# Two-layer trunk: gated recurrence, attention, product-key experts and gated embeddings

A Trainium2 kernel in Tile, and a series of changes to it. Each change is traced through the code, then its result is given.

The hidden state stays in SBUF as eight [128, 256] tiles, while most weights stream through the three-slot pools `raws` and `halves`, are split into a high and a low part, and are multiplied by the three matmuls of `mm3` into PSUM. `peer` routes every position through eight heads of 16 experts, keeps 128 × 256 activations per partition in `A`, and multiplies them by gates. Gates of the first 176 positions are summed in DRAM in `self.G[l]` by accumulating indirect DMAs from the GpSimd queue; those of the other 80 positions are built by one-hot matmuls from `hots`. Tile's tracking of reads and writes places the semaphore waits. Among the scatters into `self.G[l]`, `declare_no_dep` frees those that cannot meet and the edges of `follow` order those that can.

## The inputs

The reference program's inputs, by name, type and shape:

~~~text
x: float32 [1, 256, 1024]
p: float32 [2, 1, 256, 256]
norm_mix: float32 [2, 1024]
a_w_in: float32 [1, 1024, 2048]
a_conv_w: float32 [1, 4, 1024]
a_conv_b: float32 [1, 1024]
a_w_r: float32 [1, 8, 128, 128]
a_w_i: float32 [1, 8, 128, 128]
a_b_r: float32 [1, 1024]
a_b_i: float32 [1, 1024]
a_lambda: float32 [1, 1024]
a_w_out: float32 [1, 1024, 1024]
kv_norm: float32 [1024]
w_kv: float32 [1024, 2048]
b_w_q: float32 [1, 1024, 1024]
b_w_o: float32 [1, 1024, 1024]
norm_ffn: float32 [2, 1024]
peer_w_q: float32 [2, 1024, 2048]
peer_sub_keys: float32 [2, 8, 2, 128, 128]
peer_u: float32 [2, 16384, 1024]
peer_v: float32 [2, 16384, 1024]
norm_ple: float32 [2, 1024]
ple_w_gate: float32 [2, 1024, 1024]
ple_w_proj: float32 [2, 256, 1024]
final_norm: float32 [1024]
~~~

## The kernel

This version passes the check below.

~~~python
from contextlib import ExitStack
import concourse.bass as bass
import concourse.tile as tile
from concourse import mybir
from concourse._compat import with_exitstack
from concourse.masks import make_identity
F32 = mybir.dt.float32
F32R = mybir.dt.float32r
BF16 = mybir.dt.bfloat16
I32 = mybir.dt.int32
U32 = mybir.dt.uint32
AF = mybir.ActivationFunctionType
ALU = mybir.AluOpType
AX = mybir.AxisListType
PSUM = bass.MemoryType.PSUM
DRAM = bass.MemoryType.DRAM
P = 128
D = 1024
C = D // P
T = 256
DEPTH = 2
NK = 128
K = 16
HEADS = 8
NG, NJ = 6, 8
X = NG * NJ
TS = P + X
LATE = 3
QT = 4
NQ = (T - TS) // QT
PIECES = 16
EPS = 1e-6
LOWEST = -3.0e38
MASKED = -1.0e30
VECS = ["norm_mix0", "norm_mix1", "conv_w0", "conv_w1", "conv_w2", "conv_w3", "conv_b",
        "b_r", "b_i", "lam", "kv_norm", "norm_ffn0", "norm_ffn1", "norm_ple0", "norm_ple1",
        "final_norm"]
class Columns:
    def __init__(self, tiles):
        self.tiles = tiles
    def __getitem__(self, key):
        n = D // len(self.tiles)
        k = key[1].start // n
        return self.tiles[k][:, key[1].start - k * n:key[1].stop - k * n]
class Trunk:
    def __init__(self, ctx, tc, a):
        self.ctx, self.tc, self.nc, self.a = ctx, tc, tc.nc, a
        nc = self.nc
        self.const = ctx.enter_context(tc.tile_pool(name="const", bufs=1))
        self.hid = ctx.enter_context(tc.tile_pool(name="hid", bufs=1))
        self.raws = ctx.enter_context(tc.tile_pool(name="raws", bufs=3))
        self.halves = ctx.enter_context(tc.tile_pool(name="halves", bufs=3))
        self.small = ctx.enter_context(tc.tile_pool(name="small", bufs=1))
        self.dram = ctx.enter_context(tc.tile_pool(name="dram", bufs=1, space=DRAM))
        self.ps_acc = ctx.enter_context(tc.tile_pool(name="ps_acc", bufs=1, space=PSUM))
        self.ps_lin = ctx.enter_context(tc.tile_pool(name="ps_lin", bufs=2, space=PSUM))
        self.ps_misc = ctx.enter_context(tc.tile_pool(name="ps_misc", bufs=2, space=PSUM))
        self.n = 0
        self.lows = []
        c = self.const
        self.vec = c.tile([P, len(VECS), C], F32, name="vec")
        self.h = self.row_of(self.hid, "h")
        nc.sync.dma_start(self.vec, a["vecs"])
        self.ready = {}
        self.asked, self.cleared = [0] * DEPTH, [0] * DEPTH
        self.head = ExitStack()
        pool = self.head.enter_context(tc.tile_pool(name="head", bufs=1, side="right", reuse_waits="tile"))
        raw = [pool.tile([P, D // 2], F32, name=f"raw{k}") for k in range(2)]
        half = [self.pair(pool, [P, D // 2], f"w{k}") for k in range(2)]
        for i in range(C):
            nc.sync.dma_start(self.h[i], a["xT"][:, i])
            if i in (1, 3):
                nc.sync.dma_start(raw[i // 2], a["w_in"][C, :, i // 2 * 512:(i // 2 + 1) * 512])
        for k in range(2):
            self.split(raw[k], *half[k])
        self.ready["w_in", C] = [Columns([half[0][x], half[1][x]]) for x in range(2)]
        self.ahead("w_in", C + 1)
        self.mean = c.tile([P, 1], F32, name="mean")
        nc.vector.memset(self.mean, 1.0 / D)
        self.eps = c.tile([P, 1], F32, name="eps")
        nc.vector.memset(self.eps, EPS)
        self.least = c.tile([P, 1], F32, name="least")
        nc.vector.memset(self.least, 1.3e-35)
        self.ident = c.tile([P, P], F32, name="ident")
        make_identity(nc, self.ident)
        self.iota = c.tile([P, K], BF16, name="iota")
        nc.gpsimd.iota(self.iota, pattern=[[1, K]], base=0, channel_multiplier=0,
                       allow_small_or_imprecise_dtypes=True)
        self.pos = c.tile([P, 1], F32, name="pos")
        nc.gpsimd.iota(self.pos, pattern=[[P, 1]], base=0, channel_multiplier=1,
                       allow_small_or_imprecise_dtypes=True)
        self.more = c.tile([P, X], F32, name="more")
        nc.gpsimd.iota(self.more, pattern=[[1, X]], base=P, channel_multiplier=0,
                       allow_small_or_imprecise_dtypes=True)
        self.ints = c.tile([P, NK], F32, name="ints")
        nc.gpsimd.iota(self.ints, pattern=[[1, NK]], base=0, channel_multiplier=0,
                       allow_small_or_imprecise_dtypes=True)
        self.zero = c.tile([P, 128], F32, name="zero")
        nc.vector.memset(self.zero, 0.0)
        self.G = [self.dram.tile([NK * NK * TS, 1], F32, name=f"G{l}") for l in range(DEPTH)]
        self.turned = [[self.dram.tile([P, X], dt, name=f"turned{k}{l}") for k, dt in enumerate((I32, F32))]
                       for l in range(DEPTH)]
    def row_of(self, pool, name):
        return [pool.tile([P, T], F32, name=f"{name}{i}") for i in range(C)]
    def uid(self, s):
        self.n += 1
        return f"{s}_{self.n}"
    def v(self, name, c):
        return self.vec[:, VECS.index(name), c:c + 1]
    def split(self, raw, hi, lo):
        self.copied = self.nc.scalar.copy(out=hi, in_=raw)
        self.lows.append(self.nc.vector.tensor_tensor(out=lo, in0=raw, in1=hi.bitcast(F32), op=ALU.subtract))
        return hi, lo
    def pair(self, pool, shape, tag, bufs=None):
        return [pool.tile(shape, F32R, tag=tag + k, name=self.uid(tag + k), bufs=bufs) for k in "HL"]
    def temp(self):
        return self.small.tile([P, T], F32, tag="temp", name=self.uid("temp"), bufs=2)
    def load(self, dst, src):
        with self.tc.issue_after(self.fetched.ins):
            self.nc.sync.dma_start(dst, src)
    def ahead(self, name, i, pool=None):
        self.ready[name, i] = self.fetch(name, i, pool)
    def fetch(self, name, i, pool=None):
        if (name, i) in self.ready:
            return self.ready.pop((name, i))
        raw = self.raws.tile([P, D], F32, tag="raw", name=self.uid("raw"))
        self.fetched = self.nc.sync.dma_start(raw, self.a[name][i])
        return self.split(raw, *self.pair(pool or self.halves, [P, D], "w"))
    def mm3(self, out, sH, sL, mH, mL, start, stop):
        mm = self.nc.tensor.matmul
        mm(out, lhsT=sH, rhs=mH, start=start, stop=False, skip_group_check=True)
        mm(out, lhsT=sH, rhs=mL, start=False, stop=False, skip_group_check=True)
        mm(out, lhsT=sL, rhs=mH, start=False, stop=stop, skip_group_check=True)
    def lin(self, name, i, xs, ps=None):
        wH, wL = self.fetch(name, i)
        if ps is None:
            ps = self.ps_lin.tile([P, T], F32, tag="lin", name=self.uid("lin"))
        for c in range(C):
            s = slice(c * P, (c + 1) * P)
            self.mm3(ps, wH[:, s], wL[:, s], xs[c][0], xs[c][1], c == 0, c == C - 1)
        return ps
    def lins(self, name, tiles, xs, ps=None, abreast=None):
        ps = ps or (lambda k: self.ps_lin.tile([P, T], F32, tag="lin", name=self.uid("lin")))
        n = abreast or 2
        first = [(self.fetch(name, i), ps(k)) for k, i in enumerate(tiles[:n])]
        for cs in ([c] for c in range(C)) if abreast else (range(C - 1), (C - 1,)):
            for (wH, wL), out in first:
                for c in cs:
                    s = slice(c * P, (c + 1) * P)
                    self.mm3(out, wH[:, s], wL[:, s], xs[c][0], xs[c][1], c == 0, c == C - 1)
        for _, out in first:
            yield out
        for k, i in enumerate(tiles[n:]):
            yield self.lin(name, i, xs, ps(k + n))
    def gain(self, pool, c, g, tag):
        hi, lo = self.pair(pool, [P, T], f"{tag}{c}")
        self.nc.scalar.activation(hi, self.h[c], AF.Copy, scale=self.v(g, c))
        self.lows.append(self.nc.vector.scalar_tensor_tensor(
            out=lo, in0=self.h[c], scalar=self.v(g, c), in1=hi.bitcast(F32), op0=ALU.mult, op1=ALU.subtract))
        return hi, lo
    def tally(self, pool, c, adder, tables=None):
        nc = self.nc
        if c == 0:
            self.tot = pool.tile([P, T], F32, tag="tot", name=self.uid("tot"))
        sq = pool.tile([P, T], F32, tag="sq", name=self.uid("sq"), bufs=2) if c else self.tot
        if c == C - 1:
            with self.tc.issue_after(tables.ins):
                tables = nc.scalar.preload_act_table_set("sqrt_and_others")
            with self.tc.issue_after(tables.ins):
                nc.scalar.activation(sq, self.h[c], AF.Square)
            adder = nc.vector
        else:
            nc.scalar.activation(sq, self.h[c], AF.Square)
        if c:
            adder.tensor_tensor(out=self.tot, in0=self.tot, in1=sq, op=ALU.add)
        if c < C - 1:
            return
        ps = self.ps_misc.tile([P, 512], F32, tag="misc", name=self.uid("ss"))
        for t in range(2):
            nc.tensor.matmul(ps[:, T + t:T + t + 1], lhsT=self.tot[:, t * P:(t + 1) * P], rhs=self.mean,
                             start=True, stop=True)
        r = self.small.tile([P, 2], F32, tag="r", name=self.uid("r"))
        self.sqrt = nc.scalar.activation(r, ps[:, T:T + 2], AF.Sqrt, bias=self.eps)
        nc.vector.reciprocal(r, r)
        for t in range(2):
            nc.tensor.matmul(ps[:, t * P:(t + 1) * P], lhsT=r[:, t:t + 1].to_broadcast([P, P]), rhs=self.ident,
                             start=True, stop=True)
        self.rstd = ps[:, :T], r
    def rstd_sb(self, pool):
        ps, r = self.rstd
        row = pool.tile([P, T], F32, tag="row", name=self.uid("row"))
        self.nc.scalar.copy(out=row, in_=ps)
        return row, r
    def add_h(self, c, ps):
        self.nc.vector.tensor_tensor(out=self.h[c], in0=self.h[c], in1=ps, op=ALU.add)
    def clear_some(self, l):
        self.asked[l] += 1
        if self.asked[l] % 3 and self.cleared[l] < PIECES:
            self.clear(l, self.cleared[l])
            self.cleared[l] += 1
    def clear(self, l, k):
        g = self.G[l].rearrange("(p k r f) one -> k p r (f one)", k=PIECES, p=NK, f=128)
        self.load(g[k], self.zero.unsqueeze(1).to_broadcast([P, NK * TS // PIECES // 128, 128]))
        assert NK * TS % (PIECES * 128) == 0
    def rglru(self):
        nc, a, tc = self.nc, self.a, self.tc
        V = nc.vector
        with ExitStack() as ph:
            pool = ph.enter_context(tc.tile_pool(name="lru", bufs=1, reuse_waits="tile"))
            gates = [pool.tile([P, 2, 2, P], F32, name=f"gates{i}") for i in range(C // 2)]
            G = nc.gpsimd
            lam = self.vec[:, VECS.index("lam"), :]
            tiny = lambda s: pool.tile([P, C], F32, name=self.uid(s))
            e, d, s, s2, acc, m = (tiny(k) for k in ("e", "d", "s", "s2", "acc", "m"))
            V.scalar_tensor_tensor(out=e, in0=lam, scalar=-1.0, in1=lam, op0=ALU.mult, op1=ALU.max)
            V.tensor_scalar(out=m, in0=lam, scalar1=-1.0, scalar2=0.0, op0=ALU.mult, op1=ALU.max)
            last = nc.scalar.activation(e, e, AF.Exp, scale=-1.0)
            xs = []
            for c in range(C):
                xs.append(self.gain(pool, c, "norm_mix0", "x"))
                self.tally(pool, c, V, last)
            row, _ = self.rstd_sb(pool)
            G.tensor_scalar(out=d, in0=e, scalar1=2.0, scalar2=None, op0=ALU.add)
            V.reciprocal(d, d)
            G.tensor_tensor(out=s, in0=e, in1=d, op=ALU.mult)
            G.tensor_tensor(out=s2, in0=s, in1=s, op=ALU.mult)
            G.tensor_scalar(out=acc, in0=s2, scalar1=1.0 / 21, scalar2=1.0 / 19, op0=ALU.mult, op1=ALU.add)
            for k in range(17, 0, -2):
                G.tensor_tensor(out=acc, in0=acc, in1=s2, op=ALU.mult)
                G.tensor_scalar(out=acc, in0=acc, scalar1=1.0 / k, scalar2=None, op0=ALU.add)
            G.tensor_tensor(out=acc, in0=acc, in1=s, op=ALU.mult)
            sp8, nsp8 = tiny("sp8"), tiny("nsp8")
            G.tensor_scalar(out=m, in0=m, scalar1=8.0, scalar2=None, op0=ALU.mult)
            G.tensor_scalar(out=acc, in0=acc, scalar1=16.0, scalar2=None, op0=ALU.mult)
            G.tensor_tensor(out=sp8, in0=acc, in1=m, op=ALU.add)
            G.tensor_scalar(out=nsp8, in0=sp8, scalar1=-1.0, scalar2=None, op0=ALU.mult)
            xc, rg, ig, av = (self.row_of(pool, k) for k in ("xc", "rg", "ig", "av"))
            spare = lambda k: self.ps_acc.tile([P, T], F32, tag=f"acc{k % 4}", name=self.uid("x"))
            lins = self.lins("w_in", range(C, 2 * C), xs, spare)
            for c in range(C):
                ps = next(lins)
                if c % 2 == 0:
                    if c + 1 < C:
                        self.ahead("w_in", C + c + 1)
                    self.load(gates[c // 2], a["w_gates"][c // 2])
                self.clear_some(0)
                o = xc[c]
                xb = pool.tile([P, T], F32, tag="xb", name=self.uid("xb"), bufs=2)
                V.tensor_tensor(out=xb, in0=ps, in1=row, op=ALU.mult)
                nc.scalar.activation(o, xb, AF.Identity, scale=self.v("conv_w3", c), bias=self.v("conv_b", c))
                for j in range(1, 4):
                    V.scalar_tensor_tensor(out=o[:, j:], in0=xb[:, :T - j], scalar=self.v(f"conv_w{3 - j}", c),
                                           in1=o[:, j:], op0=ALU.mult, op1=ALU.add)
                g = self.ps_misc.tile([P, 2, T], F32, tag="misc", name=self.uid("gate"))
                nc.tensor.matmul(g[:, 0], lhsT=gates[c // 2][:, c % 2, 0], rhs=o, start=True, stop=True)
                nc.tensor.matmul(g[:, 1], lhsT=gates[c // 2][:, c % 2, 1], rhs=o, start=True, stop=True)
                nc.scalar.activation(rg[c], g[:, 0], AF.Sigmoid, bias=self.v("b_r", c))
                last = nc.scalar.activation(ig[c], g[:, 1], AF.Sigmoid, bias=self.v("b_i", c))
            y = []
            for c in range(C):
                ps = self.lin("w_in", c, xs, self.ps_acc.tile([P, T], F32, tag=f"acc{c % 4}", name=self.uid("y")))
                self.clear_some(0)
                y.append(pool.tile([P, T], F32, name=f"y{c}"))
                V.tensor_tensor(out=y[c], in0=ps, in1=row, op=ALU.mult)
                r = rg[c]
                with tc.issue_after(last.ins):
                    nc.scalar.activation(av[c], r, AF.Exp, scale=nsp8[:, c:c + 1])
                    tanh = nc.scalar.activation(r, r, AF.Tanh, scale=sp8[:, c:c + 1])
                sq = pool.tile([P, T], F32, tag="asq", name=self.uid("asq"), bufs=2)
                G.tensor_tensor(out=sq, in0=av[c], in1=av[c], op=ALU.mult)
                V.scalar_tensor_tensor(out=r, in0=sq, scalar=1.0, in1=r, op0=ALU.add, op1=ALU.mult)
                G.tensor_tensor(out=ig[c], in0=ig[c], in1=xc[c], op=ALU.mult)
            for i in range(3):
                self.ahead("w_out", i, None if i else pool)
            for c in range(C):
                with tc.issue_after(tanh.ins):
                    sqrt = nc.scalar.activation(rg[c], rg[c], AF.Sqrt, bias=self.least)
            gs = []
            for c in range(-4, C):
                if c >= 0:
                    with tc.issue_after(sqrt.ins):
                        nc.scalar.activation(y[c], y[c], AF.Gelu_apprx_tanh)
                    V.tensor_tensor(out=y[c], in0=xc[c], in1=y[c], op=ALU.mult)
                    gs.append(self.split(y[c], *self.pair(pool, [P, T], f"g{c}")))
                k = c + 4
                if k < C:
                    (G if k >= 4 else V).tensor_tensor(out=ig[k], in0=ig[k], in1=rg[k], op=ALU.mult)
                    V.tensor_tensor_scan(out=xc[k], data0=av[k], data1=ig[k], initial=0.0,
                                         op0=ALU.mult, op1=ALU.add)
            split = self.copied
            self.head.close()
            self.before_peer()
            for c, ps in enumerate(self.lins("w_out", range(C), gs, spare, 3)):
                self.add_h(c, ps)
                self.x0.append(self.gain(self.first, c, "norm_ffn0", "x"))
                self.tally(self.first, c, G, split)
                self.clear_some(0)
            for i in range(2):
                self.ahead("w_q0", i)
    def attention(self):
        nc, a, V, tc = self.nc, self.a, self.nc.vector, self.tc
        with ExitStack() as ph:
            pool = ph.enter_context(tc.tile_pool(name="att", bufs=1, reuse_waits="tile"))
            work = ph.enter_context(tc.tile_pool(name="attw", bufs=2, reuse_waits="tile"))
            ntri = pool.tile([P, P], F32, name="ntri")
            nones = pool.tile([P, P], F32, name="nones")
            valid = pool.tile([P, P], F32, name="valid")
            hide = pool.tile([P, P], BF16, name="hide")
            identb = pool.tile([P, P], BF16, name="identb")
            make_identity(nc, identb)
            V.memset(nones, -1.0)
            nc.gpsimd.affine_select(out=ntri, in_=nones, pattern=[[-1, P]], compare_op=ALU.is_ge, fill=0.0,
                                    base=0, channel_multiplier=1)
            V.memset(valid, 1.0)
            nc.gpsimd.affine_select(out=valid, in_=valid, pattern=[[1, P]], compare_op=ALU.is_gt, fill=0.0,
                                    base=0, channel_multiplier=-1)
            V.tensor_scalar(out=hide, in0=valid, scalar1=-MASKED, scalar2=MASKED, op0=ALU.mult, op1=ALU.add)
            kT = self.row_of(pool, "kT")
            vv = pool.tile([P, 2, D], F32, name="vv")
            os = [self.pair(pool, [P, T], f"o{g}") for g in range(C)]
            xk = self.xk
            row, r = self.rstd_sb(pool)
            with tc.issue_after(self.sqrt.ins):
                tables = nc.scalar.preload_act_table_set("natural_log_exp_and_others")
            xq = []
            spare = lambda k: self.ps_acc.tile([P, T], F32, tag=f"acc{k % 4}", name=self.uid("k"))
            for c, ps in enumerate(self.lins("w_k", range(C), xk, spare)):
                self.clear_some(1)
                V.tensor_tensor(out=kT[c], in0=ps, in1=row, op=ALU.mult)
                xq.append(self.gain(pool, c, "norm_mix1", "xq"))
            acc = [self.ps_acc.tile([P, 512], F32, tag=f"acc{i}", name=self.uid("acc")) for i in range(4)]
            for c in range(C):
                wH, wL = self.fetch("w_v", c)
                self.clear_some(1)
                for i in range(4):
                    ts, ns = slice((i // 2) * P, (i // 2 + 1) * P), slice((i % 2) * 512, (i % 2 + 1) * 512)
                    self.mm3(acc[i], xk[c][0][:, ts], xk[c][1][:, ts], wH[:, ns], wL[:, ns], c == 0, c == C - 1)
            for i in range(2):
                self.ahead("w_qa", i)
            for i in range(4):
                nc.scalar.activation(vv[:, i // 2, (i % 2) * 512:(i % 2 + 1) * 512], acc[i], AF.Copy,
                                     scale=r[:, i // 2:i // 2 + 1])
            for g in range(C):
                ps = self.lin("w_qa", g, xq)
                self.clear_some(1)
                qT = work.tile([P, T], F32, tag="qT", name=self.uid("qT"))
                V.scalar_tensor_tensor(out=qT, in0=ps, scalar=0.125, in1=row, op0=ALU.mult, op1=ALU.mult)
                oT = self.temp()
                for j in range(2):
                    hs = slice(j * 64, (j + 1) * 64)
                    z = self.ps_misc.tile([P, 384], F32, tag="misc", name=self.uid("z"))
                    mm = nc.tensor.matmul
                    mm(z[:, :T], lhsT=kT[g][hs, :P], rhs=qT[hs, :], start=True, stop=False, skip_group_check=True)
                    mm(z[:, T:], lhsT=kT[g][hs, P:], rhs=qT[hs, P:], start=False, stop=False, skip_group_check=True)
                    sp = work.tile([P, 384], F32, tag="sp", name=self.uid("sp"))
                    nc.scalar.activation(sp, z, AF.Abs)
                    with tc.issue_after(tables.ins):
                        nc.scalar.activation(sp, sp, AF.Exp, scale=-1.0)
                        nc.scalar.activation(sp, sp, AF.Ln, bias=1.0)
                    V.scalar_tensor_tensor(out=sp, in0=z, scalar=0.0, in1=sp, op0=ALU.max, op1=ALU.add)
                    for b in (0, T):
                        V.tensor_tensor(out=sp[:, b:b + P], in0=sp[:, b:b + P], in1=valid, op=ALU.mult)
                    mm(z[:, :P], lhsT=identb, rhs=hide, start=False, stop=False, skip_group_check=True)
                    mm(z[:, T:], lhsT=identb, rhs=hide, start=False, stop=False, skip_group_check=True)
                    mm(z, lhsT=ntri, rhs=sp, start=False, stop=False, skip_group_check=True)
                    mm(z[:, P:T], lhsT=nones, rhs=sp[:, T:], start=False, stop=True, skip_group_check=True)
                    A = work.tile([P, 384], F32, tag="A", name=self.uid("A"))
                    exp = nc.scalar.activation(A, z, AF.Exp)
                    o = self.ps_acc.tile([P, 512], F32, tag=f"acc{j}", name=self.uid("o"))
                    cs = slice(g * P + j * 64, g * P + (j + 1) * 64)
                    mm(o[hs, :T], lhsT=vv[:, 0, cs], rhs=A[:, :T], start=True, stop=False, skip_group_check=True)
                    mm(o[hs, P:T], lhsT=vv[:, 1, cs], rhs=A[:, T:], start=False, stop=True, skip_group_check=True)
                    V.tensor_copy(out=oT[hs, :], in_=o[hs, :T])
                self.split(oT, *os[g])
            split = self.copied
            self.before_peer()
            for c, ps in enumerate(self.lins("w_o", range(C), os)):
                self.add_h(c, ps)
                self.x0.append(self.gain(self.first, c, "norm_ffn1", "x"))
                self.tally(self.first, c, nc.gpsimd, split)
                self.clear_some(1)
            for i in range(2):
                self.ahead("w_q1", i)
        self.side.close()
    def route(self, l, hd, pool, xs, r):
        nc, a, V = self.nc, self.a, self.nc.vector
        tl = lambda shape, dt, s, bufs=None: pool.tile(shape, dt, tag=s, name=self.uid(s), bufs=bufs)
        keys = tl([P, 2, NK], F32, "keys")
        self.load(keys, a[f"keys{l}"][:, 2 * hd:2 * hd + 2])
        ps_s = self.ps_acc.tile([P, 2, 2, NK], F32, tag=f"acc{hd % 4}", name=self.uid("ps_s"))
        if hd == 0:
            pss = list(self.lins(f"w_q{l}", range(2), xs))
        else:
            spare = lambda p: self.ps_acc.tile([P, T], F32, tag=f"acc{2 + p}", name=self.uid("q")) if hd == 1 else None
            pss = [self.lin(f"w_q{l}", 2 * hd + p, xs, spare(p)) for p in range(2)]
        for p in range(2):
            qT = self.small.tile([P, T], F32, tag="qT", name=self.uid("qT"), bufs=2)
            nc.scalar.copy(out=qT, in_=pss[p])
            for t in range(2):
                nc.tensor.matmul(ps_s[:, t, p], lhsT=qT[:, t * P:(t + 1) * P], rhs=keys[:, p],
                                 start=True, stop=True)
        S = ps_s
        sv, si = tl([P, 2, 2, K], F32, "sv"), tl([P, 2, 2, K], U32, "si")
        for t in range(2):
            for p in range(2):
                yield
                s, s2 = S[:, t, p], tl([P, NK], F32, "s2")
                V.max(out=sv[:, t, p, :8], in_=s)
                V.match_replace(out=s2, in_to_replace=sv[:, t, p, :8], in_values=s, imm_value=LOWEST)
                V.max(out=sv[:, t, p, 8:], in_=s2)
                V.max_index(out=si[:, t, p, :8], in_max=sv[:, t, p, :8], in_values=s)
                V.max_index(out=si[:, t, p, 8:], in_max=sv[:, t, p, 8:], in_values=s2)
        yield
        sif = tl([P, 2, 2, K], BF16, "sif")
        V.tensor_copy(out=sif, in_=si)
        cand, cand2 = tl([P, 2, 80], F32, "cand"), tl([P, 80], F32, "cand2")
        V.tensor_tensor(out=cand[:, :, :16], in0=sv[:, :, 1, :], in1=sv[:, :, 0, 0:1].to_broadcast([P, 2, 16]),
                        op=ALU.add)
        V.tensor_tensor(out=cand[:, :, 16:72].rearrange("p t (a b) -> p t a b", b=8),
                        in0=sv[:, :, 0, 1:8].unsqueeze(3).to_broadcast([P, 2, 7, 8]),
                        in1=sv[:, :, 1, 0:8].unsqueeze(2).to_broadcast([P, 2, 7, 8]), op=ALU.add)
        V.tensor_tensor(out=cand[:, :, 72:80], in0=sv[:, :, 0, 8:16],
                        in1=sv[:, :, 1, 0:1].to_broadcast([P, 2, 8]), op=ALU.add)
        cv, ci = tl([P, 2, K], F32, "cv"), tl([P, 2 * K], U32, "ci")
        for t in range(2):
            s = cand[:, t]
            V.max(out=cv[:, t, :8], in_=s)
            V.match_replace(out=cand2, in_to_replace=cv[:, t, :8], in_values=s, imm_value=LOWEST)
            V.max(out=cv[:, t, 8:], in_=cand2)
            V.max_index(out=ci[:, t * K:t * K + 8], in_max=cv[:, t, :8], in_values=s)
            V.max_index(out=ci[:, t * K + 8:(t + 1) * K], in_max=cv[:, t, 8:], in_values=cand2)
            if t == 0:
                yield
        yield
        gt, gs = tl([P, 2, K], F32, "gt"), tl([P, 2, 1], F32, "gs")
        V.tensor_tensor(out=gt, in0=cv, in1=cv[:, :, 0:1].to_broadcast([P, 2, K]), op=ALU.subtract)
        if r is not None:
            V.tensor_tensor(out=gt, in0=gt, in1=r.unsqueeze(2).to_broadcast([P, 2, K]), op=ALU.mult)
        nc.scalar.activation(gt, gt, AF.Exp)
        row, col = tl([P, 2 * K], U32, "row"), tl([P, 2 * K], U32, "col")
        V.tensor_scalar(out=row, in0=ci, scalar1=3, scalar2=None, op0=ALU.logical_shift_right)
        V.tensor_scalar(out=col, in0=ci, scalar1=7, scalar2=None, op0=ALU.bitwise_and)
        ab, tail, b8 = tl([P, 2 * K, 2], BF16, "ab"), tl([P, 2 * K], F32, "tail"), tl([P, 2 * K], F32, "b8")
        V.scalar_tensor_tensor(out=tail, in0=row, scalar=9.0, in1=col, op0=ALU.is_equal, op1=ALU.mult)
        V.tensor_scalar(out=b8, in0=row, scalar1=1.0, scalar2=8.0, op0=ALU.is_equal, op1=ALU.mult)
        V.tensor_scalar(out=ab[:, :, 0], in0=row, scalar1=-1.0, scalar2=0.0, op0=ALU.add, op1=ALU.max)
        V.tensor_tensor(out=ab[:, :, 0], in0=ab[:, :, 0], in1=tail, op=ALU.add)
        V.tensor_tensor(out=ab[:, :, 1], in0=col, in1=tail, op=ALU.subtract)
        V.tensor_tensor(out=ab[:, :, 1], in0=ab[:, :, 1], in1=b8, op=ALU.add)
        yield
        hot = tl([P, 4 * K, K], BF16, "hot")
        V.tensor_tensor(out=hot, in0=self.iota.unsqueeze(1).to_broadcast([P, 4 * K, K]),
                        in1=ab.rearrange("p k x -> p (k x)").unsqueeze(2).to_broadcast([P, 4 * K, K]),
                        op=ALU.is_equal)
        yield
        h4 = hot.rearrange("p (t k x) a -> p t k (x a)", t=2, x=2)
        V.tensor_tensor(out=h4, in0=h4,
                        in1=sif.rearrange("p t x a -> p t (x a)").unsqueeze(2).to_broadcast([P, 2, K, 2 * K]),
                        op=ALU.mult)
        yield
        ks = slice(hd * K, (hd + 1) * K)
        V.tensor_reduce(out=self.picks[:, :, ks].rearrange("p t k x -> p t (k x)"),
                        in_=hot.rearrange("p (t m) a -> p t m a", t=2), axis=AX.X, op=ALU.add)
        first, second = self.picks[:, 0, ks, 0], self.picks[:, 0, ks, 1]
        ef, ei = tl([P, K], F32, "ef"), self.places[:, ks]
        V.scalar_tensor_tensor(out=ef, in0=second, scalar=float(NK), in1=first, op0=ALU.mult, op1=ALU.add)
        V.tensor_scalar(out=ei, in0=ef, scalar1=float(TS), scalar2=self.pos, op0=ALU.mult, op1=ALU.add)
        V.tensor_reduce(out=gs, in_=gt, axis=AX.X, op=ALU.add)
        V.reciprocal(gs, gs)
        V.tensor_tensor(out=self.shares[:, :, ks], in0=gt, in1=gs.to_broadcast([P, 2, K]), op=ALU.mult)
        if hd < HEADS - LATE:
            self.scatter(l, hd)
        yield
    def scatter(self, l, hd):
        assert self.cleared[l] == PIECES
        mates = []
        for k in range(hd * K, (hd + 1) * K):
            i = self.nc.gpsimd.indirect_dma_start(
                out=self.G[l][:, :], out_offset=bass.IndirectOffsetOnAxis(ap=self.places[:, k:k + 1], axis=0),
                in_=self.shares[:, 0, k:k + 1], in_offset=None, compute_op=ALU.add)
            for q in mates:
                self.tc.declare_no_dep(i.ins, q.ins, reason="a head's experts are distinct")
            for q, _ in self.mores:
                self.tc.declare_no_dep(i.ins, q.ins, reason="other positions")
            for q in self.firsts[-K:]:
                self.follow(i, q)
            mates.append(i)
        self.firsts += mates
    def follow(self, i, q):
        self.tc.add_manual_dep(i.ins, q.ins.name, mybir.DependencyInfo(
            mybir.DependencyClass.Sync, mybir.DependencyReason.DATA), reason="the same positions")
    def scatter_more(self, l, hd):
        for g in range(NG):
            i = self.nc.gpsimd.indirect_dma_start(
                out=self.G[l][:, :], out_offset=bass.IndirectOffsetOnAxis(ap=self.place2[:, hd, g:g + 1], axis=0),
                in_=self.gate2[:, hd, g:g + 1], in_offset=None, compute_op=ALU.add)
            for q in self.firsts:
                self.tc.declare_no_dep(i.ins, q.ins, reason="other positions")
            for q, round in self.mores:
                if round != g:
                    self.tc.declare_no_dep(i.ins, q.ins, reason="other positions")
            if hd:
                self.follow(i, self.mores[-NG][0])
            self.mores.append((i, g))
    def turn_more(self, l, pool, turned):
        V = self.nc.vector
        place = pool.tile([P, X], I32, name=self.uid("tplace"))
        ef, gate = self.which[:, 1, :X], self.gate[:, 0, :X]
        V.scalar_tensor_tensor(out=ef, in0=self.which[:, 1, :X], scalar=float(NK), in1=self.which[:, 0, :X],
                               op0=ALU.mult, op1=ALU.add)
        V.scalar_tensor_tensor(out=place, in0=ef, scalar=float(TS), in1=self.more, op0=ALU.mult, op1=ALU.add)
        V.tensor_copy(out=gate, in_=turned[:, 2, :X])
        for src, via, dst in ((place, self.turned[l][0], self.place2), (gate, self.turned[l][1], self.gate2)):
            self.load(via[:, :], src)
            self.load(dst, via.rearrange("(h k) (j g) -> (k j) h g", h=HEADS, g=NG))
    def turn_picks(self, pool):
        nc, V = self.nc, self.nc.vector
        ps = self.ps_acc.tile([P, 3, P], F32, tag="acc3", name=self.uid("turn"))
        for i, src in enumerate((self.picks[:, 1, :, 0], self.picks[:, 1, :, 1], self.shares[:, 1])):
            nc.tensor.matmul(ps[:, i], lhsT=src, rhs=self.ident, start=True, stop=True)
        which = pool.tile([P, 2, P], F32, name=self.uid("which"))
        gate = pool.tile([P, 2, P], F32R, name=self.uid("gate"))
        nc.scalar.copy(out=which, in_=ps[:, :2])
        nc.scalar.copy(out=gate[:, 0, X:], in_=ps[:, 2, X:])
        V.tensor_tensor(out=gate[:, 1, X:], in0=ps[:, 2, X:], in1=gate[:, 0, X:].bitcast(F32), op=ALU.subtract)
        self.which, self.gate = which, gate.bitcast(F32)
        return ps
    def hots(self, pool, q):
        V = self.nc.vector
        ts = slice(X + q * QT, X + (q + 1) * QT)
        second = pool.tile([P, QT, NK], F32R, tag="second", name=self.uid("second"), bufs=2)
        V.tensor_tensor(out=second, in0=self.ints.unsqueeze(1).to_broadcast([P, QT, NK]),
                        in1=self.which[:, 1, ts].unsqueeze(2).to_broadcast([P, QT, NK]), op=ALU.is_equal)
        first = pool.tile([P, QT, 2, NK], F32R, tag="first", name=self.uid("first"), bufs=2)
        for j in range(QT):
            t = X + q * QT + j
            for x in range(2):
                V.tensor_scalar(out=first[:, j, x], in0=self.ints, scalar1=self.which[:, 0, t:t + 1],
                                scalar2=self.gate[:, x, t:t + 1], op0=ALU.is_equal, op1=ALU.mult)
        return second, first
    def bank_of_gates(self, q, hots, A, e):
        nc, V = self.nc, self.nc.vector
        second, first = hots
        ps = self.ps_acc.tile([P, QT, NK], F32, tag=f"acc{q % 4}", name=self.uid("gates"))
        for j in range(QT):
            for x in range(2):
                nc.tensor.matmul(ps[:, j], lhsT=second[:, j], rhs=first[:, j, x], start=j == 0 and x == 0,
                                 stop=x == 1, skip_group_check=True)
        ps = ps.rearrange("p j e -> p e j")
        ts = slice(TS + q * QT, TS + (q + 1) * QT)
        V.tensor_tensor(out=A[:, :e, ts], in0=A[:, :e, ts], in1=ps[:, :e], op=ALU.mult)
        nc.scalar.copy(out=A[:, e:, ts], in_=ps[:, e:])
    def before_peer(self):
        self.early_pool, self.first_pool = ExitStack(), ExitStack()
        self.early, self.first = (st.enter_context(self.tc.tile_pool(name=n, bufs=1, side="right", reuse_waits="tile"))
                                  for st, n in ((self.early_pool, "early"), (self.first_pool, "first")))
        self.x0 = []
    def peer(self, l):
        nc, a, V, tc = self.nc, self.a, self.nc.vector, self.tc
        NB, TAIL, NX = 4, 2, 2
        self.side = side = ExitStack()
        with ExitStack() as ph:
            ph.enter_context(self.early_pool)
            early = self.early
            with ExitStack() as up:
                pool = up.enter_context(tc.tile_pool(name="up", bufs=1, reuse_waits="tile"))
                self.picks = pool.tile([P, 2, HEADS * K, 2], F32, name=self.uid("picks"))
                self.shares = pool.tile([P, 2, HEADS * K], F32, name=self.uid("shares"))
                self.places = pool.tile([P, HEADS * K], I32, name=self.uid("places"))
                self.place2 = pool.tile([P, HEADS, NG], I32, name=self.uid("place2"))
                self.gate2 = pool.tile([P, HEADS, NG], F32, name=self.uid("gate2"))
                self.firsts, self.mores = [], []
                stage = up.enter_context(ExitStack())
                rt = stage.enter_context(tc.tile_pool(name="route", bufs=1, reuse_waits="tile"))
                with self.first_pool:
                    row, r = self.rstd
                    heads = [self.route(l, hd, rt, self.x0, r) for hd in range(NX)]
                    next(heads[0])
                    xs = []
                    for c in range(C):
                        x = self.temp()
                        V.scalar_tensor_tensor(out=x, in0=self.h[c], scalar=self.v(f"norm_ffn{l}", c),
                                               in1=row, op0=ALU.mult, op1=ALU.mult)
                        xs.append(self.split(x, *self.pair(pool, [P, T], f"x{c}")))
                    for hd in heads[1:]:
                        next(hd)
                acts = ph.enter_context(tc.tile_pool(name="acts", bufs=1, side="right", reuse_waits="tile"))
                A = acts.tile([P, NK, T], F32, name=self.uid("act"))
                while self.cleared[l] < PIECES:
                    self.clear_some(l)
                heads += [self.route(l, hd, rt, xs, None) for hd in range(NX, HEADS)]
                pieces = (hd for hd in heads for _ in hd)
                made, done, begun = [], 0, None
                for e in range(NK):
                    if begun is None and e >= 4:
                        for _ in range(2):
                            with tc.issue_after(self.lows[-1].ins):
                                if next(pieces, None) is None:
                                    begun = begun or e
                        if begun:
                            stage.close()
                            rt = stage.enter_context(tc.tile_pool(name="hots", bufs=1, reuse_waits="tile"))
                            with tc.issue_after(self.lows[-1].ins):
                                self.turn_more(l, rt, self.turn_picks(rt))
                            late = list(range(HEADS - LATE, HEADS))
                            for hd in range(HEADS):
                                if late:
                                    self.scatter(l, late.pop(0))
                                self.scatter_more(l, hd)
                    bank = self.ps_misc.tile([P, T], F32, tag="misc", name=self.uid("u")) if e % 4 > 1 else None
                    ps = self.lin(f"u{l}", e, xs, bank)
                    if begun:
                        with tc.issue_after(self.lows[-1].ins):
                            for hots in made:
                                self.bank_of_gates(NQ - 1 - done, hots, A, e)
                                done += 1
                            until = min(NQ, NQ * (e - begun + 1) // (NK - 3 - begun))
                            made = [self.hots(rt, NQ - 1 - q) for q in range(done, until)]
                    split = T - QT * done
                    if done:
                        g = rt.tile([P, T - TS], F32, tag="gelu", name=self.uid("gelu"), bufs=2)[:, :QT * done]
                        nc.scalar.activation(g, ps[:, split:], AF.Gelu_apprx_tanh)
                    gelu = nc.scalar.activation(A[:, e, :split], ps[:, :split], AF.Gelu_apprx_tanh)
                    if done:
                        V.tensor_tensor(out=A[:, e, split:], in0=g, in1=A[:, e, split:], op=ALU.mult)
                assert done == NQ
            acc = [self.ps_acc.tile([P, 2, T], F32, tag=f"acc{i}", name=self.uid("acc")) for i in range(4)]
            proj_pool = side.enter_context(tc.tile_pool(name="proj", bufs=1, reuse_waits="tile"))
            late = ph.enter_context(tc.tile_pool(name="late", bufs=3, reuse_waits="tile"))
            def gates(e):
                pool = late if e else early
                gt = pool.tile([P, NB, TS], F32, tag="gt", name=self.uid("gt"))
                self.load(gt, self.G[l].rearrange("(p e t) one -> p e (t one)", p=NK, t=TS)[:, e:e + NB])
                return gt
            ahead, tail = gates(0), []
            for e in range(NK):
                if e % NB == 0:
                    gt, ahead = ahead, gates(e + NB) if e + NB < NK else None
                gp = early if e < 2 else late
                with tc.issue_after(self.lows[-3].ins):
                    V.tensor_tensor(out=A[:, e, :TS], in0=A[:, e, :TS], in1=gt[:, e % NB], op=ALU.mult)
                wH, wL = self.split(A[:, e], *self.pair(gp, [P, T], "a", 2 if e < 2 else None))
                tail.append((e, self.fetch(f"v{l}", e), (wH, wL)))
                if NK - TAIL <= e < NK - 1:
                    continue
                for b in range(4):
                    for k, (vH, vL), (wH, wL) in tail:
                        for c in (2 * b, 2 * b + 1):
                            s = slice(c * P, (c + 1) * P)
                            self.mm3(acc[b][:, c % 2], vH[:, s], vL[:, s], wH, wL,
                                     k == 0 and c % 2 == 0, k == NK - 1)
                tail = []
        self.nextx = side.enter_context(tc.tile_pool(name="nextx", bufs=1, reuse_waits="tile"))
        self.xk, self.ys = [], []
        with ExitStack() as ph:
            pool = ph.enter_context(tc.tile_pool(name="ple", bufs=1, reuse_waits="tile"))
            proj = self.proj(l, proj_pool)
            for i in range(2):
                self.ahead(f"w_gate{l}", i)
            xs = []
            for c in range(C):
                self.add_h(c, acc[c // 2][:, c % 2])
                xs.append(self.gain(pool, c, f"norm_ple{l}", "x"))
                self.tally(pool, c, nc.gpsimd, gelu)
            row, _ = self.rstd_sb(pool)
            spare = lambda k: self.ps_acc.tile([P, T], F32, tag=f"acc{k % 4}", name=self.uid("gate"))
            lins = self.lins(f"w_gate{l}", range(C), xs, spare)
            gated = []
            helper = lambda c: V if c >= (C - 3 if l == DEPTH - 1 else C - 1) else nc.gpsimd
            for c in range(C + 1):
                if c < C:
                    g = pool.tile([P, T], F32, tag="gate", name=self.uid("gate"), bufs=3)
                    V.tensor_tensor(out=g, in0=next(lins), in1=row, op=ALU.mult)
                    sig = nc.scalar.activation(g, g, AF.Sigmoid)
                    gated.append(g)
                if c:
                    self.add_h(c - 1, gated[c - 1])
                    self.after_ple(l, c - 1)
                if c < C:
                    helper(c).tensor_tensor(out=g, in0=g, in1=proj[c], op=ALU.mult)
                if c:
                    self.tally(pool, c - 1, helper(c - 1), sig)
            if l == 0:
                for i in range(2):
                    self.ahead("w_k", i)
    def after_ple(self, l, c):
        if l == 0:
            self.xk.append(self.gain(self.nextx, c, "kv_norm", "xk"))
        else:
            y = self.nextx.tile([P, T], F32, name=f"y{c}")
            self.nc.vector.tensor_scalar(out=y, in0=self.h[c], scalar1=self.v("final_norm", c), scalar2=None,
                                         op0=ALU.mult)
            self.ys.append(y)
    def proj(self, l, pool):
        nc = self.nc
        raw = self.raws.tile([P, D], F32, tag="raw", name=self.uid("praw"))[:, :2 * T]
        self.load(raw, self.a["pT"][l])
        pH, pL = (x.rearrange("p (k t) -> p k t", k=2) for x in self.split(raw, *self.pair(pool, [P, 2 * T], "p")))
        ws = [self.fetch(f"w_proj{l}", k) for k in range(2)]
        proj = self.row_of(pool, "proj")
        for c in range(C):
            ps = self.ps_lin.tile([P, T], F32, tag="lin", name=self.uid("proj"))
            s = slice(c * P, (c + 1) * P)
            for k in range(2):
                self.mm3(ps, ws[k][0][:, s], ws[k][1][:, s], pH[:, k], pL[:, k], k == 0, k == 1)
            nc.scalar.copy(out=proj[c], in_=ps)
        return proj
    def finish(self):
        r, _ = self.rstd
        with self.tc.tile_pool(name="fin", bufs=1, reuse_waits="tile") as pool:
            for c in range(0, C, 2):
                y = pool.tile([P, 2, T], F32, name=f"y{c}")
                for k in range(2):
                    self.nc.vector.tensor_tensor(out=y[:, k], in0=self.ys[c + k], in1=r, op=ALU.mult)
                self.nc.sync.dma_start(self.a["out"][:, c:c + 2], y)
        self.side.close()
    def run(self):
        self.rglru()
        self.peer(0)
        self.attention()
        self.peer(1)
        self.finish()
@with_exitstack
def trunk(ctx, tc, a):
    Trunk(ctx, tc, a).run()
def layout(inputs):
    import numpy as np
    f = {k: np.asarray(v) for k, v in inputs.items()}
    def chunks(v):
        return v.reshape(C, P).T
    def tiles(w):
        k, n = w.shape
        t = w.reshape(k // P, P, n // P, P).transpose(2, 1, 0, 3)
        return np.ascontiguousarray(t).reshape(n // P, P, k)
    vec = {"norm_mix0": f["norm_mix"][0], "norm_mix1": f["norm_mix"][1], "conv_b": f["a_conv_b"][0],
           "b_r": f["a_b_r"][0], "b_i": f["a_b_i"][0], "lam": f["a_lambda"][0], "kv_norm": f["kv_norm"],
           "norm_ffn0": f["norm_ffn"][0], "norm_ffn1": f["norm_ffn"][1],
           "norm_ple0": f["norm_ple"][0], "norm_ple1": f["norm_ple"][1], "final_norm": f["final_norm"]}
    for j in range(4):
        vec[f"conv_w{j}"] = f["a_conv_w"][0, j]
    d = {"vecs": np.stack([chunks(vec[n]) for n in VECS], axis=1),
         "xT": f["x"][0].T.reshape(C, P, T).transpose(1, 0, 2),
         "pT": f["p"][:, 0].transpose(0, 2, 1).reshape(DEPTH, 2, P, T).transpose(0, 2, 1, 3).reshape(DEPTH, P, 2 * T),
         "w_in": tiles(f["a_w_in"][0]),
         "w_out": tiles(f["a_w_out"][0]),
         "w_gates": np.stack([f["a_w_r"][0], f["a_w_i"][0]], axis=1).reshape(C // 2, 2, 2, P, P).transpose(0, 3, 1, 2, 4),
         "w_k": tiles(f["w_kv"][:, :D]),
         "w_v": f["w_kv"][:, D:].reshape(C, P, D),
         "w_qa": tiles(f["b_w_q"][0]),
         "w_o": tiles(f["b_w_o"][0])}
    for l in range(DEPTH):
        d[f"w_q{l}"] = tiles(f["peer_w_q"][l])
        d[f"keys{l}"] = f["peer_sub_keys"][l].reshape(2 * HEADS, NK, P).transpose(2, 0, 1)
        d[f"u{l}"] = f["peer_u"][l].reshape(NK, NK, C, P).transpose(0, 3, 2, 1).reshape(NK, P, D)
        d[f"v{l}"] = f["peer_v"][l].reshape(NK, P, D)
        d[f"w_gate{l}"] = tiles(f["ple_w_gate"][l])
        d[f"w_proj{l}"] = f["ple_w_proj"][l].reshape(2, P, D)
    return {k: np.ascontiguousarray(v) for k, v in d.items()}
def kernel(**inputs):
    import numpy as np
    import concourse.bacc as bacc
    from concourse.bass_utils import run_bass_kernel_spmd
    arrays = layout(inputs)
    nc = bacc.Bacc("TRN2", target_bir_lowering=False, num_devices=1, dynamic_dma_scratch_size=4096)
    a = {k: nc.dram_tensor(k, v.shape, mybir.dt.from_np(v.dtype), kind="ExternalInput").ap()
         for k, v in arrays.items()}
    a["out"] = nc.dram_tensor("out", (P, C, T), F32, kind="ExternalOutput").ap()
    with tile.TileContext(nc) as tc:
        trunk(tc, a)
    r = run_bass_kernel_spmd(nc, [arrays], core_ids=[0])
    o = r.results[0]["out"]
    return np.ascontiguousarray(o.transpose(1, 0, 2).reshape(D, T).T).reshape(1, T, D)
~~~

## The check

Each version is built for the chip and then run in the instruction-level simulator with its race detector on. The run must end, and the outputs must be finite and agree with the reference within bounds. A version can fail by a data race (a PSUM bank conflict among them), a semaphore race, a deadlock, NaN or inf, wrong values, a read of memory that it has not written, or a refusal by the build. The simulator fills memory that was never written with NaN and refuses most reads of bytes that still belong to an earlier tile. Tile gives a tile its slot at its first write; tiles of one tag take their slots in the order in which the code first writes them, while other ready work may be reordered; a deadlock over slots is found when the kernel is built.

## Change 1, to the kernel above

~~~diff
--- before.py
+++ after.py
@@ -521,8 +521,8 @@
         which = pool.tile([P, 2, P], F32, name=self.uid("which"))
         gate = pool.tile([P, 2, P], F32R, name=self.uid("gate"))
         nc.scalar.copy(out=which, in_=ps[:, :2])
-        nc.scalar.copy(out=gate[:, 0, X:], in_=ps[:, 2, X:])
-        V.tensor_tensor(out=gate[:, 1, X:], in0=ps[:, 2, X:], in1=gate[:, 0, X:].bitcast(F32), op=ALU.subtract)
+        nc.scalar.copy(out=gate[:, 0], in_=ps[:, 2])
+        V.tensor_tensor(out=gate[:, 1], in0=ps[:, 2], in1=gate[:, 0].bitcast(F32), op=ALU.subtract)
         self.which, self.gate = which, gate.bitcast(F32)
         return ps
     def hots(self, pool, q):
~~~

The change makes `turn_picks` write all columns of both halves of `gate` from `ps[:, 2]`, where it wrote only columns from `X` on. Two things are to be checked: whether `turn_more`'s copy of `turned[:, 2, :X]` into `gate[:, 0, :X]` lands after the new copy and subtract have used those columns, and whether `gate2` receives the full fp32 shares and `hots` its unchanged columns.

`turn_picks` is evaluated first, as the argument in `self.turn_more(l, rt, self.turn_picks(rt))`. In it ScalarE writes `gate[:, 0]`, and VectorE reads that half and writes `gate[:, 1]`. `turn_more` then issues `V.tensor_copy(out=gate, in_=turned[:, 2, :X])` onto `self.gate[:, 0, :X]`, 48 columns of the same tile. There the copy is a write after ScalarE's write and a write after the subtract's read. Both are tracked on the tile and waited for, so the copy lands last.

All 128 columns of `ps[:, 2]` are written, because the third matmul streams the 128 columns of `self.ident`. The copy goes through the F32 view, so full fp32 words replace ScalarE's rounded high part before `self.load(via[:, :], src)` reads them for `gate2`. `hots` reads `self.gate[:, x, t:t + 1]` with `t` from 48 to 48 + 19 × 4 + 3 = 127. Those columns get the same copy and the same difference, column for column. Columns 0 to 47 of `gate[:, 1]` have no reader.

Verdict: it passes the check.

Result: the version passed the check.

## Change 2, to the kernel above

~~~diff
--- before.py
+++ after.py
@@ -504,8 +504,8 @@
             self.mores.append((i, g))
     def turn_more(self, l, pool, turned):
         V = self.nc.vector
-        place = pool.tile([P, X], I32, name=self.uid("tplace"))
-        ef, gate = self.which[:, 1, :X], self.gate[:, 0, :X]
+        place, ef = pool.tile([P, X], I32, name=self.uid("tplace")), pool.tile([P, X], F32, name=self.uid("tef"))
+        gate = pool.tile([P, X], F32, name=self.uid("tgate"))
         V.scalar_tensor_tensor(out=ef, in0=self.which[:, 1, :X], scalar=float(NK), in1=self.which[:, 0, :X],
                                op0=ALU.mult, op1=ALU.add)
         V.scalar_tensor_tensor(out=place, in0=ef, scalar=float(TS), in1=self.more, op0=ALU.mult, op1=ALU.add)
~~~

The change gives `turn_more` its own tiles for `ef` and `gate`, in place of the first `X` columns of `self.which` and `self.gate`. Two things are to be checked: whether the `hots` pool holds both tiles in slots of their own beside everything else then live, and whether every later reader of `self.which` and `self.gate` touches only columns that are still written.

The pool `hots` is opened with `bufs=1` after `stage.close()` has ended `route`. Per partition it holds `which` and `gate` from `turn_picks` at 1,024 bytes each, `second` at 2 × 2,048, `first` at 2 × 4,096, `gelu` at 2 × 320, and now three tiles of `turn_more` at 192 each: 15,552 bytes. Live beside it are `const` 2,400, `hid` 8,192, `raws` 12,288, `halves` 24,576, `small` 4,128, `up` 20,352, `early` 6,912 and `acts` 131,072, together 209,920.

The Trainium skill's "SBUF — State Buffer" gives 224 KiB per partition, less the descriptor scratch, here `dynamic_dma_scratch_size=4096`. That leaves at most 229,376 − 4,096 = 225,280 bytes. The pools ask for 209,920 + 15,552 = 225,472, which is at least 192 too many.

The readers are in order. `hots` indexes both tiles from column `X` on, and `turn_more` reads only columns of `which` that `nc.scalar.copy(out=which, in_=ps[:, :2])` wrote. The pool still cannot be placed, so the build refuses it.

Verdict: the build refuses it.

Result: the version was refused by the build.

~~~text
ValueError: Not enough space for pool "hots" with 15.1875 kb per partition, max_allocated=0 in MemoryType.SB. There was 14.84375 kb per partition left
  Pool allocated at kernel.py:602
  line 769, in kernel: trunk(tc, a)
~~~

## Change 3, to the kernel above

~~~diff
--- before.py
+++ after.py
@@ -482,13 +482,8 @@
                 self.tc.declare_no_dep(i.ins, q.ins, reason="a head's experts are distinct")
             for q, _ in self.mores:
                 self.tc.declare_no_dep(i.ins, q.ins, reason="other positions")
-            for q in self.firsts[-K:]:
-                self.follow(i, q)
             mates.append(i)
         self.firsts += mates
-    def follow(self, i, q):
-        self.tc.add_manual_dep(i.ins, q.ins.name, mybir.DependencyInfo(
-            mybir.DependencyClass.Sync, mybir.DependencyReason.DATA), reason="the same positions")
     def scatter_more(self, l, hd):
         for g in range(NG):
             i = self.nc.gpsimd.indirect_dma_start(
@@ -500,7 +495,8 @@
                 if round != g:
                     self.tc.declare_no_dep(i.ins, q.ins, reason="other positions")
             if hd:
-                self.follow(i, self.mores[-NG][0])
+                before = mybir.DependencyInfo(mybir.DependencyClass.Sync, mybir.DependencyReason.DATA)
+                self.tc.add_manual_dep(i.ins, self.mores[-NG][0].ins.name, before, reason="the same positions")
             self.mores.append((i, g))
     def turn_more(self, l, pool, turned):
         V = self.nc.vector
~~~

The change removes `follow` and the edges it added between heads in `scatter`, and writes the same kind of edge inline in `scatter_more`. Two things are to be checked: whether one head's accumulates into `self.G[l]` complete before the next head's accumulates to the same positions begin, and whether the inline edge in `scatter_more` joins the same instructions with the same class as before.

Each scatter accumulates into `out=self.G[l][:, :]`, the whole tensor, at index expert × 176 + position. Partition p is position p in every head, and two heads may pick one expert there, giving equal indices. The late loop writes `scatter` for head 5 (columns 80 to 95), six scatters of `scatter_more`, then head 6 (columns 96 to 111). Tile's access history joins a whole-tensor write to the write before it. For column 96 that is the newest entry of `self.mores`, and for columns 97 to 111 it is a mate; both are declared free. Without `for q in self.firsts[-K:]`, no edge reaches head 5's sixteen scatters.

The Trainium skill's "DMA: Bandwidth & Descriptors" says that a shared queue does not order two DMAs, and that an accumulate loses a write landing between its read and its own write. Head 6 can read an element that head 5 is still adding to.

In `scatter_more`, the inline edge names the same `self.mores[-NG][0]` with class `Sync`, and no call of `follow` is left. The race lies in `scatter`.

Verdict: it fails with a data race.

Result: the version failed with a data race.

~~~text
RaceCondition: Single-core race (core 0)
READ(G1_142) without proper synchronization with prior op WRITE(G1_142) that updates DMASW5_49 to 544, but this READ only waited on DMASW5_49 >= 528. Both are SDMA packets (numbered per (queue, engine) ring, over the whole run, in the order their producers registered them): prior is packet #269 on SWDGE queue 0 (qPoolDynamic) engine 5; current is packet #276 on SWDGE queue 0 (qPoolDynamic) engine 5: same ring (engine 5), but no packet from #269 up to (not including) #276 carries DMB, and a bit on the later packet itself orders nothing before it. Remedy: DMB on the earlier packet (or one betwee [cut]
[cut]
~~~
